# A change to a kernel

A Trainium2 kernel in raw Bass. Each change is traced through the code before it is run; then its result is given, and at the end why.

## The inputs

From the reference program:

~~~python
D_MODEL = 1024
BATCH = 1
SEQ = 256
DEPTH = 1
EPS = 1e-5
ROPE_THETA = 10000.0
GLA_HEADS = 4
GLA_DK = 64
GLA_DV = 128
GLA_GATE_RANK = 16
GLA_GATE_TEMP = 16.0
GLA_CHUNK = 64
GLA_QK = GLA_HEADS * GLA_DK
GLA_V = GLA_HEADS * GLA_DV
DIL_PAIRS = ((128, 1), (512, 4), (2048, 16))
DIL_GROUPS = 3
DIL_HEADS = 4
DIL_HEAD_DIM = 128
DIL_BLOCK = 128
DIL_W = DIL_GROUPS * DIL_HEADS * DIL_HEAD_DIM
DIL_OUT = DIL_HEADS * DIL_HEAD_DIM
N_BRANCHES = 2
MEM_LEN = 256
XATTN_HEADS = 4
XATTN_HEAD_DIM = 128
N_EXPERTS = 32
TOP_K = 4
D_FF = D_MODEL
SWIGLU_ALPHA = 1.702
SWIGLU_LIMIT = 7.0
MOE_BLOCK = 256
IN_SIZES = (GLA_QK, GLA_QK, GLA_V, GLA_V, GLA_GATE_RANK, DIL_W, DIL_W, DIL_W)
D_IN = 2 * GLA_QK + 2 * GLA_V + GLA_GATE_RANK + 3 * DIL_W
kernel_name = "hybrid_gla_dilated_moe_block"
~~~

The reference program's inputs, by name, type and shape:

~~~text
x: float32 [1, 256, 1024]
mem: float32 [1, 256, 1024]
positions: int32 [1, 256]
norm1_g: float32 [1, 1024]
w_in: float32 [1, 1024, 6160]
w_gla_a2: float32 [1, 16, 256]
b_gla_a2: float32 [1, 256]
gla_norm_g: float32 [1, 512]
w_branch_gla: float32 [1, 512, 1024]
w_branch_dil: float32 [1, 512, 1024]
w_branch_gate: float32 [1, 1024, 2048]
b_branch_gate: float32 [1, 2048]
w_mix_out: float32 [1, 1024, 1024]
norm2_g: float32 [1, 1024]
mem_norm_g: float32 [1, 1024]
w_xq: float32 [1, 1024, 512]
w_xkv: float32 [1, 1024, 1024]
w_xo: float32 [1, 512, 1024]
norm3_g: float32 [1, 1024]
w_router: float32 [1, 1024, 32]
b_router: float32 [1, 32]
w_gate: float32 [1, 32, 1024, 1024]
b_gate: float32 [1, 32, 1024]
w_up: float32 [1, 32, 1024, 1024]
b_up: float32 [1, 32, 1024]
w_down: float32 [1, 32, 1024, 1024]
b_down: float32 [1, 32, 1024]
final_norm_g: float32 [1024]
~~~

## The kernel

This version passes the check below. Parts that the changes do not touch are left out, as marked.

~~~python
from contextlib import ExitStack
import numpy as np
import concourse.bass as bass
from concourse import mybir
F32 = mybir.dt.float32
F16 = mybir.dt.float16
I32 = mybir.dt.int32
U32 = mybir.dt.uint32
ALU = mybir.AluOpType
ACT = mybir.ActivationFunctionType
AX = mybir.AxisListType.X
P = 128
T = 256
TT = T // P
D = 1024
C = D // P
M = 256
EPS = 1e-5
DK = 64
GH = 4
DH = 128
NG = 3
NH = 4
SUB = 32
NSUB = P // SUB
E = 32
TOPK = 4
SLOTS = 64
EG = 4
GROUPS = E // EG
ROUNDS = T // SLOTS
LIMIT = 7.0
ALPHA = 1.702
NEG = -1.0e30
GLA_SCALE = DK ** -0.5
ATT_SCALE = DH ** -0.5
TWO_PI_HI = 6.28125
TWO_PI_LO = 2 * np.pi - TWO_PI_HI
MAGIC = 12582912.0
UNIT = 4096
NSLOT = 8
EARLY = 3
BANKS = 8
HALVES = ["q_g", "k_g", "v_g0", "v_g1", "r_g0", "r_g1"]
# ... lines 45 to 47 left out
HALF = 2048
WS = 64.0
FILLS = ["vec"] + [f"x_T{i}" for i in range(4)] + ["q_g", "k_g", "alr", "v_g0", "v_g1", "r_g0", "r_g1", "lg"]
# ... lines 51 to 71 left out
LAST_FILL = {k: k for k in HALVES if k in FILLS}
LAST_FILL.update({"gla0": "bg1", "dil0": "bd1", "gla1": "bg3", "dil1": "bd3", "xv1": "xv11", "xo0": "xo01", "xo1": "xo11"})
_N = FILLS.index("f_T0")
BANK = {f: i % BANKS if i < _N else (i - _N) % 4 for i, f in enumerate(FILLS)}
TURN = {f: sum(BANK[e] == BANK[f] for e in FILLS[:i]) for i, f in enumerate(FILLS)}
USES = [sum(BANK[f] == b for f in FILLS) for b in range(BANKS)]
def _program(nc, A, out):
    ctx = ExitStack()
    with ctx:
        def sb(name, shape, dt=F32):
            return ctx.enter_context(nc.sbuf_tensor(name, shape, dt))
        def sem(name):
            return ctx.enter_context(nc.semaphore(name))
# ... lines 85 to 110 left out
        def region(r, at, *shape):
            n = int(np.prod(shape))
            v = r[:, at:at + n]
            if len(shape) == 1:
                return v
            names = "abcdef"[:len(shape)]
            return v.rearrange(f"p ({' '.join(names)}) -> p {' '.join(names)}",
                               **{k: s for k, s in zip(names[1:], shape[1:])})
# ... lines 119 to 121 left out
        kr = region(ring, at + 3072, NG * 2, 2, T)
        vd = region(ring, at + 6144, TT, NG * NH * DH)
        brows = region(ring, at + 6144, 2, D)
        kS = region(ring, at + 9216, 2, TT, NSUB, P)
        S = region(ring, at + 11264, 2, 9 * P)
        rot = region(ring, at + 11264, 2, 2, T)
        PT = region(ring, at + 13568, 2, NG, 3 * P)
        B = region(ring, at + 13568, 2, T)
# ... lines 130 to 137 left out
        def parts(r, at, chunks):
            return r[:, at:at + chunks * T].bitcast(F16).rearrange("p (k c t) -> p k c t", k=2, c=chunks)
        def paired(u):
            return cut[u % EARLY].rearrange("p k (i c n) -> p k i c n", i=2, c=C)
        def rotary_cut(u, part, i):
            src = raw[u % EARLY].rearrange("p (c i n) -> p c i n", c=2 * C, i=2)
            dst = cut[u % EARLY].rearrange("p k (i c n) -> p k i c n", i=2, c=2 * C)
            return dst[:, part, i], src[:, :, i]
# ... lines 146 to 148 left out
        memx = region(reg_m, 0, TT, D)
# ... lines 150 to 158 left out
        w2 = region(reg_g, 2304, T)
        w_alr = region(reg_g, 2560, C, 16)
# ... lines 161 to 183 left out
        xq = region(reg_l, 0, NH, T)
# ... lines 185 to 189 left out
        pos_i = region(reg_l, 512, T).bitcast(I32)
        invf = region(reg_l, 768, 1)
# ... lines 192 to 195 left out
        idx_f = region(reg_l, 2064, TT, TOPK)
        top = region(reg_l, 2080, TT, 8)
        g4 = region(reg_l, 2096, TT, TOPK)
        logit = region(reg_l, 2112, TT, E)
        pt = [ctx.enter_context(nc.psum_tensor(f"bank{b}", [P, 512], F32)) for b in range(BANKS)]
        ld_x = [sem(f"ld_x{t}") for t in range(TT)]
        ld_mem, ld_small, ld_alr, ld_route, ld_late, ld_brows, consts = (sem(n) for n in
            ("ld_mem", "ld_small", "ld_alr", "ld_route", "ld_late", "ld_brows", "consts"))
        half_ld = [sem(f"half_ld{s}") for s in range(EARLY)]
        w_high, w_low = sem("w_high"), sem("w_low")
        x_high = sem("x_high")
        alr_cut = sem("alr_cut")
        late_ld = [sem(f"late_ld{s}") for s in range(NSLOT)]
        gu_half, dn_half = sem("gu_half"), sem("dn_half")
        full = [sem(f"full{b}") for b in range(BANKS)]
        free = [sem(f"free{b}") for b in range(BANKS)]
        dve_chain, act_chain, pool_chain = sem("dve_chain"), sem("act_chain"), sem("pool_chain")
        norm_ss, norm_xn = sem("norm_ss"), sem("norm_xn")
# ... lines 214 to 230 left out
        def take(eng, name):
            eng.wait_ge(full[BANK[name]], TURN[name] + 1)
            return pt[BANK[name]]
        def emptied(eng, name):
            eng.wait_ge(free[BANK[name]], TURN[name] + 1)
        def chain(eng, s):
            count = [0]
            def link(ins):
                count[0] += 1
                ins.then_inc(s, 1)
                eng.wait_ge(s, count[0])
            return link
        def bc(ap, n):
            return ap.unsqueeze(2).to_broadcast([ap.shape[0], ap.shape[1], n])
        def mid(ap, n):
            return ap.unsqueeze(1).to_broadcast([ap.shape[0], n, ap.shape[1]])
        OFF_QG, OFF_VG, OFF_RG, OFF_AL, OFF_QD = 0, 512, 1024, 1536, 1552
        w_in = A["w_in"][0].rearrange("(c p) n -> p c n", p=P)
# ... lines 249 to 253 left out
        SRC = {"q_g": w_in[:, :, OFF_QG:OFF_QG + 256], "k_g": w_in[:, :, OFF_QG + 256:OFF_VG]}
# ... lines 255 to 270 left out
        def expert_groups(eng, body):
            with eng.Fori(0, GROUPS) as n:
                body(n, n)
            eng.wait_ge(over_ready, 1)
            more = eng.value_load(over[0:1, 0:1], min_val=0, max_val=1)
            with eng.If(more > 0):
                with eng.Fori(1, ROUNDS) as r:
                    if eng.engine == nc.vector.engine:
                        next_round(eng, r)
                    with eng.Fori(0, GROUPS) as n:
                        body(n, r * GROUPS + n)
                eng.nop()
        @block.sync
        def _(sp):
            xt_src = A["x"][0].rearrange("(t p) d -> p t d", p=P)
            for t in range(TT):
                sp.dma_start(h[:, t, :], xt_src[:, t, :]).then_inc(ld_x[t], 16)
            for u, name in enumerate(HALVES):
                if u >= EARLY:
                    sp.wait_ge(w_low, u - EARLY + 1)
                sp.dma_start(raw[u % EARLY].rearrange("p (c n) -> p c n", n=SRC[name].shape[2]), SRC[name])\
                    .then_inc(half_ld[u % EARLY], 16)
            mats = [A[k][0].rearrange("e (p c) n -> e p (c n)", c=C) for k in ("w_gate", "w_up", "w_down")]
            ORDER = ((0, 0), (1, 0), (0, 1), (1, 1), (2, 0), (2, 1))
            def load(v, e, m, half):
                s = v % NSLOT
                src = mats[m][bass.ds(e, 1), :, half * UNIT:(half + 1) * UNIT]
                sp.dma_start(slot[s], src.rearrange("e p n -> p (e n)")).then_inc(late_ld[s], 16)
            per = 6 * EG
            LEFT = (gu_half, gu_half, h_full, h_full, dn_half, y_full)
            def slot_left(v, e0):
                sp.wait_ge(LEFT[(v - NSLOT) % 6], e0 + ((v - NSLOT) // 6 + 1))
            for v in range(per):
                if v == 0:
                    sp.wait_ge(w_low, len(HALVES))
                elif v == 1:
                    take(sp, "xo11")
                elif v == EARLY:
                    take(sp, "pv1")
                elif v >= NSLOT:
                    slot_left(v, 0)
                load(v, v // 6, *ORDER[v % 6])
            def body(n, k):
                for v in range(per):
                    slot_left(v, k * EG)
                    load(v, n * EG + v // 6, *ORDER[v % 6])
            with sp.Fori(1, GROUPS) as n:
                body(n, n)
            sp.wait_ge(over_ready, 1)
            more = sp.value_load(over[0:1, 0:1], min_val=0, max_val=1)
            with sp.If(more > 0):
                with sp.Fori(1, ROUNDS) as r:
                    with sp.Fori(0, GROUPS) as n:
                        body(n, r * GROUPS + n)
                sp.nop()
            for t in range(TT):
                sp.wait_ge(fin_ready, t + 1)
                sp.dma_start(out[0, t * P:(t + 1) * P, :], out_sb[:, t, :]).then_inc(stored, 16)
            sp.wait_ge(stored, 16 * TT)
        SMALL = 16 * 9
        @block.gpsimd
        def _(pool):
            link = chain(pool, pool_chain)
            roots = [0]
            def root(a, b):
                roots[0] += 1
                pool.wait_ge(root_asked, roots[0])
                pool.tensor_tensor(st[:, a:b], st[:, a:b], neg_half[:, 0:b - a], ALU.pow).then_inc(root_done, 1)
            link(pool.memset(ident[:], 0.0))
            pool.affine_select(out=ident[:], in_=ident[:], compare_op=ALU.not_equal, fill=1.0, base=0,
                               pattern=[[-1, P]], channel_multiplier=1).then_inc(consts, 1)
            link(pool.memset(neg_half[:], -0.5))
            root(0, 2)
            link(pool.memset(tri16[:], 1.0 / 16))
            pool.affine_select(out=tri16[:], in_=tri16[:], compare_op=ALU.is_ge, fill=0.0, base=0,
                               pattern=[[1, P]], channel_multiplier=-1).then_inc(consts, 1)
            link(pool.memset(tri_s[:], 1.0))
            pool.affine_select(out=tri_s[:], in_=tri_s[:], compare_op=ALU.is_gt, fill=0.0, base=0,
                               pattern=[[1, P]], channel_multiplier=-1).then_inc(consts, 1)
            pool.memset(ones[:], 1.0).then_inc(consts, 1)
            pool.memset(alr[0:32, :], 1.0).then_inc(consts, 1)
            pool.memset(kS, 0.0).then_inc(consts, 1)
            pool.iota(iota_s[:], pattern=[[1, SLOTS]], base=0, channel_multiplier=0,
                      allow_small_or_imprecise_dtypes=True).then_inc(consts, 1)
            pool.iota(iota_e[:], pattern=[[1, E]], base=0, channel_multiplier=0,
                      allow_small_or_imprecise_dtypes=True).then_inc(consts, 1)
            pool.iota(diff_i, pattern=[[1, P]], base=T, channel_multiplier=-1).then_inc(consts, 1)
            pool.dma_start(w_rt[:], A["w_router"][0].rearrange("(p c) e -> p c e", c=C)).then_inc(ld_route, 16)
            pool.dma_start(b_rt[:], A["b_router"]).then_inc(ld_route, 16)
            pool.dma_start(g3[:], A["norm3_g"][0].rearrange("(p c) -> p c", c=C)).then_inc(ld_route, 16)
            link(pool.memset(masks[:, 0:2, :], 0.0))
            pool.affine_select(out=masks[:, 0, :], in_=masks[:, 0, :], compare_op=ALU.is_ge, fill=NEG, base=0,
                               pattern=[[1, P]], channel_multiplier=-1).then_inc(masks_ready, 1)
            pool.wait_ge(mod_ready, 1)
            for m in (1, 3, 5):
                pool.affine_select(out=masks[:, m, :], in_=masks[:, m, :], compare_op=ALU.is_ge, fill=NEG,
                                   base=0, pattern=[[-1, P]], channel_multiplier=1).then_inc(masks_ready, 1)
            root(2, 4)
            root(8, 12)
            root(12, 16)
            root(4, 6)
            take(pool, "xo11")
            pool.dma_start(b_dn[0:E, :], A["b_down"][0]).then_inc(ld_late, 16)
            pool.dma_start(gfin, A["final_norm_g"].rearrange("(a n) -> a n", a=1).to_broadcast([P, D]))\
                .then_inc(ld_late, 16)
            root(6, 8)
            pool.wait_ge(ld_late, 16 * 2)
            root(56, 57)
            root(58, 59)
        @block.scalar
        def _(act):
            link = chain(act, act_chain)
            for name, at_row, n in (("norm1_g", 0, 8), ("mem_norm_g", 8, 8), ("norm2_g", 16, 8),
                                    ("gla_norm_g", 24, 4), ("b_branch_gate", 28, 16)):
                act.dma_start(rows[at_row:at_row + n, :],
                              A[name][0].rearrange("(c p) -> c p", p=P)).then_inc(ld_small, 16)
            act.dma_start(w2[0:16, :], A["w_gla_a2"][0]).then_inc(ld_small, 16)
            act.dma_start(w2[16:17, :], A["b_gla_a2"]).then_inc(ld_small, 16)
            act.dma_start(invf, A["inv_freq"]).then_inc(ld_small, 16)
            act.dma_start(pos_i, A["positions"].to_broadcast([P, T])).then_inc(ld_small, 16)
            act.dma_start(w_alr, w_in[:, :, OFF_AL:OFF_AL + 16]).then_inc(ld_alr, 16)
            for i, k in enumerate(("b_gate", "b_up")):
                act.dma_start(brows[0:E, i, :], A[k][0]).then_inc(ld_brows, 16)
            act.dma_start(memx, A["mem"][0].rearrange("(t p) d -> p t d", p=P)).then_inc(ld_mem, 16)
            def copy(dst, src):
                return act.activation(dst, src, ACT.Copy)
            def unscaled(dst, src):
                return act.activation(dst, src, ACT.Copy, scale=1 / WS)
            def free_bank(name):
                return free[BANK[name]]
            halves = [0]
            def cut_ahead(name):
                while halves[0] < min(HALVES.index(name) + 3, len(HALVES)):
                    u = halves[0]
                    halves[0] += 1
                    act.wait_ge(half_ld[u % EARLY], 16 * (u // EARLY + 1))
                    if u >= EARLY:
                        take(act, LAST_FILL[HALVES[u - EARLY]])
                    if HALVES[u][:3] in ("q_d", "k_d"):
                        for i in range(2):
                            dst, src = rotary_cut(u, 0, i)
                            ins = act.activation(dst, src, ACT.Copy, scale=WS)
                    else:
                        ins = act.activation(cut[u % EARLY][:, 0, :], raw[u % EARLY], ACT.Copy, scale=WS)
                    ins.then_inc(w_high, 1)
            def high(dst, src, scale):
                act.activation(dst, src, ACT.Copy, scale=scale).then_inc(x_high, 1)
            def high_T(prefix, q, dst, gain):
                b = take(act, f"{prefix}{q}")
                for i in range(2):
                    high(dst[:, 0, 2 * q + i, :], b[:, i * T:(i + 1) * T], gain[:, 2 * q + i:2 * q + i + 1])
            def squares(norm, src, junk, t, part, n):
                act.activation(junk[:, t, part * n:(part + 1) * n], src[:, t, part * n:(part + 1) * n], ACT.Square,
                               accum_out=ssq[:, norm, t, part:part + 1]).then_inc(norm_ss, 1)
            for t in range(TT):
                act.wait_ge(ld_x[t], 16)
                squares(0, h, xn, t, 0, D)
            cut_ahead("q_g")
            emptied(act, "vec")
            for q in range(4):
                high_T("x_T", q, aT, vT[:, 0:8])
            for i in range(2):
                act.wait_ge(trig_in, i + 1)
                act.activation(cs[:, i, :], trig[:, 2, :], ACT.Sin).then_inc(trig_out, 1)
            for name, dst in (("q_g", qg), ("k_g", kg)):
                cut_ahead(name)
                b = take(act, name)
                if name == "q_g":
                    act.wait_ge(trig_in, 2)
                unscaled(dst.rearrange("p a b -> p (a b)"), b[:]).then_inc(free_bank(name), 1)
            act.wait_ge(ld_alr, 16)
            act.activation(w_alr16[:, 0], w_alr, ACT.Copy, scale=WS).then_inc(alr_cut, 1)
            b = take(act, "alr")
            act.wait_ge(consts, 9)
            act.activation(alr[0:16, :], b[0:16, 0:T], ACT.Copy, scale=1 / WS).then_inc(free_bank("alr"), 1)
            act.wait_ge(masks_ready, 1)
            act.wait_ge(mod_ready, 1)
            def two_tiles(b):
                return b[:].rearrange("p (t n) -> p t n", t=TT)
# ... lines 450 to 461 left out
            act.activation(lnz, lnz, ACT.Ln, bias=1.0).then_inc(ln_ready, 1)
            for g in range(NG):
                for a in range(2):
                    cut_ahead(f"q_d{g}{a}")
            b = take(act, "cum")
            copy(B.rearrange("p a b -> p (a b)"), b[:]).then_inc(free_bank("cum"), 1)
            act.wait_ge(anchors, 1)
            for fc in range(2):
                for t in range(TT):
                    cut_ahead(f"k_d{fc}{t}")
                    for i in range(NSUB):
                        a0 = t * P + i * SUB
                        act.activation(qS[:, fc, a0:a0 + SUB], B[:, fc, a0:a0 + SUB], ACT.Exp,
                                       bias=st[:, 16 + fc * 8 + t * 4 + i:17 + fc * 8 + t * 4 + i])
                        act.activation(kS[:, fc, t, i, 0:(i + 1) * SUB], B[:, fc, t * P:t * P + (i + 1) * SUB],
                                       ACT.Exp, scale=-1.0, bias=B[:, fc, a0 + SUB // 2:a0 + SUB // 2 + 1])
                act.activation(kX[:, fc, :], B[:, fc, 0:P], ACT.Exp, scale=-1.0, bias=B[:, fc, P - 1:P])
            act.activation(qX, B[:, :, P:T], ACT.Exp).then_inc(gla_exp, 1)
            act.wait_ge(ld_mem, 16)
            for t in range(TT):
                squares(1, memx, xn, t, 0, D)
            for a in range(2):
                cut_ahead(f"k_d2{a}")
            for g in range(NG):
                for a in range(2):
                    cut_ahead(f"v_d{g}{a}")
                    b = take(act, f"v_d{g}{a}")
                    o = g * 512 + a * 256
                    unscaled(vd[:, :, o:o + 256], two_tiles(b)).then_inc(free_bank(f"v_d{g}{a}"), 1)
# ... lines 491 to 498 left out
            def softmax_exp(hd):
                act.wait_ge(s_ready, hd + 1)
                for t, (c0, c1) in enumerate(((0, 3 * P), (3 * P, 9 * P))):
                    act.activation(S[:, hd % 2, c0:c1], S[:, hd % 2, c0:c1], ACT.Exp, scale=ATT_SCALE,
                                   bias=st[:, 36 + 2 * (hd % 2) + t:37 + 2 * (hd % 2) + t],
                                   accum_out=st[:, 40 + 2 * (hd % 2) + t:41 + 2 * (hd % 2) + t]).then_inc(s_exp, 1)
            def probs_T(hd):
                for g in range(2):
                    b = take(act, f"pt{hd}{g}")
                    copy(PT[:, hd % 2, g, :], b[:, 0:3 * P]).then_inc(free_bank(f"pt{hd}{g}"), 1)
            def branch_gates(q):
                cut_ahead(f"eg{q}")
                b = take(act, f"eg{q}")
                for i in range(2):
                    c = 2 * q + i
                    ins = act.activation(gates[:, c, :], b[:, i * T:(i + 1) * T], ACT.Tanh, scale=0.5 / WS,
                                         bias=vT[:, 28 + c:29 + c])
                ins.then_inc(free_bank(f"eg{q}"), 1)
            def out_T(a):
                b = take(act, f"pv{a}")
                high(odT[:, 0, 2 * a:2 * a + 2, :].rearrange("p a b -> p (a b)"), b[:], 1.0)
# ... lines 520 to 530 left out
            def x_keys(a):
                cut_ahead(f"xk{a}")
                b = take(act, f"xk{a}")
                unscaled(xk[:, 2 * a:2 * a + 2, :].rearrange("p a b -> p (a b)"), b[:])\
                    .then_inc(free_bank(f"xk{a}"), 1)
# ... lines 536 to 553 left out
            for q in range(4):
                high_T("c_T", q, aT, vT[:, 16:24])
            cut_ahead("xv1")
            def x_values(t):
                b = take(act, f"xv1{t}")
                unscaled(xv[:, t, 256:512], b[:, 0:256]).then_inc(free_bank(f"xv1{t}"), 1)
            def x_queries(a):
                cut_ahead(f"xq{a}")
                b = take(act, f"xq{a}")
                unscaled(xq[:, 2 * a:2 * a + 2, :].rearrange("p a b -> p (a b)"), b[:])\
                    .then_inc(free_bank(f"xq{a}"), 1)
            x_values(0)
            x_queries(0)
            x_values(1)
            def x_exp(hd):
                act.wait_ge(xs_max, hd + 1)
                b = pt[BANK[f"xs{hd}"]]
                for t in range(TT):
                    act.activation(xP[:, hd % 2, t, :], b[:, t * M:(t + 1) * M], ACT.Exp, scale=ATT_SCALE,
                                   bias=st[:, 44 + 2 * (hd % 2) + t:45 + 2 * (hd % 2) + t],
                                   accum_out=st[:, 48 + 2 * (hd % 2) + t:49 + 2 * (hd % 2) + t])\
                        .then_inc(xs_exp if t == 0 else free_bank(f"xs{hd}"), 1)
            def x_probs_T(hd):
                b = take(act, f"xt{hd}")
                copy(xPT[:, hd % 2].rearrange("p a b -> p (a b)"), b[:]).then_inc(free_bank(f"xt{hd}"), 1)
            def x_out_T(a):
                b = take(act, f"xpv{a}")
                high(oxT[:, 0, 2 * a:2 * a + 2, :].rearrange("p a b -> p (a b)"), b[:], 1.0)
# ... lines 582 to 592 left out
            for n in range(2):
                for t in range(TT):
                    emptied(act, f"xo{n}{t}")
                    squares(3, h, xn, t, n, 512)
            act.wait_ge(ld_route, 48)
            act.wait_ge(top_ready, 1)
            for t in range(TT):
# ... lines 600 to 626 left out
        LINKS = 2 + 3 * 2 * EG
        def next_round(dve, r):
            dve.wait_ge(round_chain, r)
            dve.tensor_scalar(place, place, -float(SLOTS), None, ALU.add).then_inc(round_chain, 1)
            dve.wait_ge(round_chain, r + 1)
            dve.memset(st[:, 62:63], 0.0)
        @block.vector
        def _(dve):
            link = chain(dve, dve_chain)
            roots = [0]
            def rsqrt_mean(dst, src, n):
                dve.tensor_scalar(dst, src, 1.0 / n, EPS, ALU.mult, ALU.add).then_inc(root_asked, 1)
                roots[0] += 1
                dve.wait_ge(root_done, roots[0])
            def free_bank(name):
                return free[BANK[name]]
            squared, halves, highs = [0], [0], [0]
            def cut_ahead(name):
                while halves[0] < min(HALVES.index(name) + 3, len(HALVES)):
                    u = halves[0]
                    halves[0] += 1
                    dve.wait_ge(w_high, u + 1)
                    if HALVES[u][:3] in ("q_d", "k_d"):
                        for i in range(2):
                            dst, src = rotary_cut(u, 1, i)
                            ins = dve.scalar_tensor_tensor(dst, src, WS, rotary_cut(u, 0, i)[0],
                                                           ALU.mult, ALU.subtract)
                    else:
                        ins = dve.scalar_tensor_tensor(cut[u % EARLY][:, 1, :], raw[u % EARLY], WS,
                                                       cut[u % EARLY][:, 0, :], ALU.mult, ALU.subtract)
                    ins.then_inc(w_low, 1)
            def low(dst, src, scale, hi):
                highs[0] += 1
                dve.wait_ge(x_high, highs[0])
                return dve.scalar_tensor_tensor(dst, src, scale, hi, ALU.mult, ALU.subtract)
            def low_T(prefix, q, dst, gain):
                b = take(dve, f"{prefix}{q}")
                highs[0] += 1
                for i in range(2):
                    c = 2 * q + i
                    highs[0] -= i
                    ins = low(dst[:, 1, c, :], b[:, i * T:(i + 1) * T], gain[:, c:c + 1], dst[:, 0, c, :])
                ins.then_inc(free_bank(f"{prefix}{q}"), 1)
            def normed(norm, nparts, src, dst, at):
                squared[0] += TT * nparts
                dve.wait_ge(norm_ss, squared[0])
                if nparts == 1:
                    rsqrt_mean(st[:, at:at + 2], ssq[:, norm, :, 0], D)
                else:
                    link(dve.reduce_sum(st[:, at:at + 2], ssq[:, norm, :, 0:nparts], AX))
                    rsqrt_mean(st[:, at:at + 2], st[:, at:at + 2], D)
                for t in range(TT):
                    dve.tensor_scalar(dst(t), src(t), st[:, at + t:at + t + 1], None, ALU.mult)\
                        .then_inc(norm_xn, 1)
            normed(0, 1, lambda t: h[:, t, :], lambda t: xn[:, t, :], 0)
            b = take(dve, "vec")
            dve.tensor_copy(vT[:, 0:24], b[:, 0:24])
            dve.tensor_scalar(vT[:, 24:28], b[:, 24:28], 0.5 / WS, None, ALU.mult)
            dve.tensor_scalar(vT[:, 28:44], b[:, 28:44], 0.5, None, ALU.mult).then_inc(free_bank("vec"), 1)
            emptied(dve, "vec")
            cut_ahead("q_g")
            for q in range(4):
                low_T("x_T", q, aT, vT[:, 0:8])
            dve.wait_ge(ld_small, SMALL)
            link(dve.tensor_copy(trig[:, 1, :], pos_i))
            link(dve.tensor_scalar(trig[:, 0, :], trig[:, 1, :], invf, None, ALU.mult))
            for i, phase in enumerate((np.pi / 2, 0.0)):
                link(dve.tensor_scalar(trig[:, 1, :], trig[:, 0, :], float(0.5 / np.pi), float(phase * 0.5 / np.pi),
                                       ALU.mult, ALU.add))
                link(dve.tensor_scalar(trig[:, 1, :], trig[:, 1, :], MAGIC, None, ALU.add))
# ... lines 697 to 707 left out
            dve.scalar_tensor_tensor(w_alr16[:, 1], w_alr, WS, w_alr16[:, 0], ALU.mult, ALU.subtract)\
                .then_inc(alr_cut, 1)
            dve.wait_ge(consts, 9)
            dve.wait_ge(masks_ready, 1)
            for m, d in ((2, 4), (4, 16)):
# ... lines 713 to 729 left out
            dve.scalar_tensor_tensor(la.rearrange("p a b -> p (a b)"), b[:], 0.0,
                                     lnz.rearrange("p a b -> p (a b)"), ALU.min, ALU.subtract)\
                .then_inc(free_bank("lg"), 1)
            def rotary(name, dst, before):
                if before:
                    emptied(dve, before)
                cut_ahead(name)
                b = take(dve, name)
                ps = b[:].rearrange("p (a b) -> p a b", a=2)
                dve.tensor_tensor(rot[:, 0], ps, mid(cs[:, 0, :], 2), ALU.mult)
                link(dve.tensor_tensor(rot[:, 1], ps, mid(cs[:, 1, :], 2), ALU.mult))
                dve.tensor_tensor(dst[:, 0, :], rot[:, 0, 0, :], rot[:, 1, 1, :], ALU.subtract)
                dve.tensor_tensor(dst[:, 1, :], rot[:, 0, 1, :], rot[:, 1, 0, :], ALU.add)\
                    .then_inc(free_bank(name), 1)
# ... lines 744 to 746 left out
            for g in range(NG):
                for a in range(2):
                    rotary(f"q_d{g}{a}", qr[:, 2 * g + a], before)
                    before = f"q_d{g}{a}"
            b = take(dve, "bias")
            dve.tensor_copy(bT[:].rearrange("p a c e -> p (a c e)"), b[:]).then_inc(free_bank("bias"), 1)
            emptied(dve, "cum")
            dve.tensor_scalar(st[:, 16:32].rearrange("p (f i) -> p f i", f=2),
                              B[:, :, SUB // 2::SUB], -1.0, None, ALU.mult).then_inc(anchors, 1)
            for a in range(2):
                rotary(f"k_d0{a}", kr[:, a], before)
                before = f"k_d0{a}"
            dve.wait_ge(gla_exp, 1)
            emptied(dve, "q_g")
            emptied(dve, "k_g")
            dve.scalar_tensor_tensor(qS, qS, 16 * GLA_SCALE, qg, ALU.mult, ALU.mult)
            dve.scalar_tensor_tensor(qX, qX, GLA_SCALE, qg[:, :, P:T], ALU.mult, ALU.mult)
            dve.tensor_tensor(kX, kX, kg[:, :, 0:P], ALU.mult)
            for t in range(TT):
                for i in range(NSUB):
                    n = (i + 1) * SUB
                    ins = dve.tensor_tensor(kS[:, :, t, i, 0:n], kS[:, :, t, i, 0:n], kg[:, :, t * P:t * P + n],
                                            ALU.mult)
            ins.then_inc(gla_qk, 1)
            for g in range(1, NG):
                for a in range(2):
                    rotary(f"k_d{g}{a}", kr[:, 2 * g + a], before)
                    before = f"k_d{g}{a}"
            for hd in range(GH):
                cut_ahead(f"v_d{hd // 2}{hd % 2}")
                b = take(dve, f"gs{hd}")
                dve.tensor_tensor(scT[:, hd, 0:2 * P].rearrange("p (a b) -> p a b", a=2),
                                  b[:, 0:2 * P].rearrange("p (a b) -> p a b", a=2), mid(tri16[:], 2), ALU.mult)
                dve.tensor_copy(scT[:, hd, 2 * P:3 * P], b[:, 2 * P:3 * P]).then_inc(free_bank(f"gs{hd}"), 1)
            normed(1, 1, lambda t: memx[:, t, :], lambda t: memx[:, t, :], 2)
            for q in range(4):
                low_T("m_T", q, memT, vT[:, 8:16])
            for a in range(2):
                cut_ahead(f"v_d2{a}")
            for t in range(TT):
                dve.wait_ge(go_ss, 4 * t + 4)
# ... lines 788 to 815 left out
            def probs(hd):
                i = hd % 2
                dve.wait_ge(s_exp, 2 * hd + 2)
                link(dve.reciprocal(st[:, 40 + 2 * i:42 + 2 * i], st[:, 40 + 2 * i:42 + 2 * i]))
                dve.tensor_scalar(S[:, i, 0:3 * P], S[:, i, 0:3 * P], st[:, 40 + 2 * i:41 + 2 * i], None, ALU.mult)
                dve.tensor_scalar(S[:, i, 3 * P:9 * P], S[:, i, 3 * P:9 * P], st[:, 41 + 2 * i:42 + 2 * i], None,
                                  ALU.mult).then_inc(s_prob, 1)
            def probs_T(hd):
                b = take(dve, f"pt{hd}2")
                dve.tensor_copy(PT[:, hd % 2, 2, :], b[:, 0:3 * P]).then_inc(free_bank(f"pt{hd}2"), 1)
            def out_low(name, dst, a):
                b = take(dve, name)
                low(dst[:, 1, 2 * a:2 * a + 2, :].rearrange("p a b -> p (a b)"), b[:], 1.0,
                    dst[:, 0, 2 * a:2 * a + 2, :].rearrange("p a b -> p (a b)")).then_inc(free_bank(name), 1)
# ... lines 830 to 863 left out
            for q in range(4):
# ... lines 865 to 867 left out
                dve.scalar_tensor_tensor(hh, b[:].rearrange("p (t n) -> p t n", t=TT), 1 / WS, hh, ALU.mult, ALU.add)\
                    .then_inc(free_bank(f"mix{q}"), 1)
            normed(2, 4, lambda t: h[:, t, :], lambda t: xn[:, t, :], 4)
            cut_ahead("xv0")
            for q in range(4):
                low_T("c_T", q, aT, vT[:, 16:24])
            for name in ("xv1", "xq0"):
                cut_ahead(name)
            def x_max(hd):
                i = hd % 2
                b = take(dve, f"xs{hd}")
                m = st[:, 32 + 2 * i:34 + 2 * i]
                link(dve.reduce_max(m, b[:].rearrange("p (a b) -> p a b", a=2), AX))
                dve.tensor_scalar(st[:, 44 + 2 * i:46 + 2 * i], m, -ATT_SCALE, None, ALU.mult)\
                    .then_inc(xs_max, 1)
            def x_prob(hd):
                i = hd % 2
                dve.wait_ge(xs_exp, hd + 1)
                emptied(dve, f"xs{hd}")
                link(dve.reciprocal(st[:, 48 + 2 * i:50 + 2 * i], st[:, 48 + 2 * i:50 + 2 * i]))
                for t in range(TT):
                    ins = dve.tensor_scalar(xP[:, i, t, :], xP[:, i, t, :], st[:, 48 + 2 * i + t:49 + 2 * i + t],
                                            None, ALU.mult)
                ins.then_inc(xs_prob, 1)
            x_max(0)
            x_max(1)
            cut_ahead("xq1")
            for hd in range(NH):
                x_prob(hd)
                if hd + 2 < NH:
                    x_max(hd + 2)
                if hd == 2:
                    out_low("xpv0", oxT, 0)
            out_low("xpv1", oxT, 1)
            for n in range(2):
                cut_ahead(f"xo{n}")
# ... lines 904 to 908 left out
            normed(3, 2, lambda t: h[:, t, :].rearrange("p (q c) -> p c q", c=C), lambda t: f[:, t], 6)
            dve.wait_ge(ld_route, 48)
            for q in range(4):
                b = take(dve, f"f_T{q}")
# ... lines 913 to 945 left out
                def link2(ins):
                    count[0] += 1
                    ins.then_inc(moe_chain, 1)
                    dve.wait_ge(moe_chain, k * LINKS + count[0])
# ... lines 950 to 990 left out
            for t in range(TT):
# ... lines 992 to 995 left out
                if t == 0:
                    dve.wait_ge(ld_late, 16 * 2)
                for i in range(2):
                    ins = dve.scalar_tensor_tensor(out_sb[:, t, i * 512:(i + 1) * 512], pt[4 + 2 * t + i][:], v,
# ... lines 1000 to 1002 left out
        def _(pe):
            mm = pe.matmul
            def fill(name):
                if TURN[name]:
                    pe.wait_ge(free[BANK[name]], TURN[name])
                return pt[BANK[name]]
            def filled(ins, name):
                ins.then_inc(full[BANK[name]], 1)
            def weights(name):
                u = HALVES.index(name)
                pe.wait_ge(w_low, u + 1)
                return cut[u % EARLY].rearrange("p k (c n) -> p k c n", n=SRC[name].shape[2])
            PASSES = ((0, 0), (0, 1), (1, 0))
            def feature_major(name, w, rhs, nk, col=0):
                b = fill(name)
                for i in range(2):
                    o = col + i * P
                    for c in range(nk):
                        for k, (pw, px) in enumerate(PASSES):
                            ins = mm(b[:, i * T:(i + 1) * T], w[:, pw, c, o:o + P], rhs[:, px, c, :],
                                     start=(c == 0 and k == 0), stop=(c == nk - 1 and k == 2))
                filled(ins, name)
            def token_major(name, w, lhs, nk, tiles, n):
                b = fill(name)
                for i, t in enumerate(tiles):
                    for c in range(nk):
                        for k, (pw, px) in enumerate(PASSES):
                            ins = mm(b[:, i * n:(i + 1) * n], lhs[:, px, c, t * P:(t + 1) * P], w[:, pw, c, 0:n],
                                     start=(c == 0 and k == 0), stop=(c == nk - 1 and k == 2))
                filled(ins, name)
            def norm_transposes(prefix, src, count):
                pe.wait_ge(norm_xn, count)
                for q in range(4):
                    b = fill(f"{prefix}{q}")
                    for i in range(2):
                        for t in range(TT):
                            ins = pe.transpose(b[:, i * T + t * P:i * T + (t + 1) * P], src(t, 2 * q + i), ident[:])
                    filled(ins, f"{prefix}{q}")
            pe.wait_ge(consts, 1)
            pe.wait_ge(ld_small, SMALL)
            b = fill("vec")
            filled(pe.transpose(b[:, 0:44], rows[0:44, :], ident[0:44, 0:44]), "vec")
            norm_transposes("x_T", lambda t, c: xn[:, t, c * P:(c + 1) * P], 2)
            for q in range(4):
                emptied(pe, f"x_T{q}")
            for k in ("q_g", "k_g"):
                feature_major(k, weights(k), aT, C)
            pe.wait_ge(consts, 9)
            pe.wait_ge(alr_cut, 2)
            b = fill("alr")
            for c in range(C):
                for k, (pw, px) in enumerate(PASSES):
                    ins = mm(b[0:16, 0:T], w_alr16[:, pw, c, :], aT[:, px, c, :], start=(c == 0 and k == 0),
                             stop=(c == C - 1 and k == 2))
            filled(ins, "alr")
            for k in ("v_g0", "v_g1", "r_g0", "r_g1"):
                token_major(k, weights(k), aT, C, (0, 1), 256)
            b = fill("lg")
            emptied(pe, "alr")
            for t in range(TT):
                ins = mm(b[:, t * T:(t + 1) * T], alr[0:17, t * P:(t + 1) * P], w2[0:17, :], start=True, stop=True)
            filled(ins, "lg")
            def rotary_halves(name):
                pe.wait_ge(w_low, HALVES.index(name) + 1)
                w = paired(HALVES.index(name))
                b = fill(name)
                for i in range(2):
                    for c in range(C):
                        for k, (pw, px) in enumerate(PASSES):
                            ins = mm(b[:, i * T:(i + 1) * T], w[:, pw, i, c, :], aT[:, px, c, :],
                                     start=(c == 0 and k == 0), stop=(c == C - 1 and k == 2))
                filled(ins, name)
            for g in range(NG):
                for a in range(2):
                    rotary_halves(f"q_d{g}{a}")
            pe.wait_ge(ld_brows, 32)
            b = fill("bias")
            for k in range(2):
# ... lines 1081 to 1094 left out
            def v_dil(g, a):
                token_major(f"v_d{g}{a}", weights(f"v_d{g}{a}"), aT, C, (0, 1), 256)
# ... lines 1097 to 1121 left out
                def one(dst, g, t):
                    for j in range(2):
                        ins = mm(dst, qr[hp, 2 * g + a, j, t * P:(t + 1) * P], kr[hp, 2 * g + a, j, 0:(t + 1) * P],
                                 start=(j == 0), stop=(j == 1))
                    return ins
# ... lines 1127 to 1136 left out
            def dil_transposes(hd):
                pe.wait_ge(s_prob, hd + 1)
                for g in range(NG):
                    b = fill(f"pt{hd}{g}")
                    for i, c0 in enumerate((g * P, 3 * P + g * T, 3 * P + g * T + P)):
                        ins = pe.transpose(b[:, i * P:(i + 1) * P], S[:, hd % 2, c0:c0 + P], ident[:])
                    filled(ins, f"pt{hd}{g}")
            def dil_out(a):
                b = fill(f"pv{a}")
                for i in range(2):
                    hd = 2 * a + i
                    for g in range(NG):
                        emptied(pe, f"pt{hd}{g}")
                        mm(b[:, i * T:(i + 1) * T], vd[:, 0, g * 512 + hd * P:g * 512 + (hd + 1) * P],
                           PT[:, i, g, 0:T], start=(g == 0), stop=False)
                    for g in range(NG):
                        ins = mm(b[:, i * T + P:(i + 1) * T], vd[:, 1, g * 512 + hd * P:g * 512 + (hd + 1) * P],
                                 PT[:, i, g, T:3 * P], start=False, stop=(g == NG - 1))
                filled(ins, f"pv{a}")
# ... lines 1156 to 1201 left out
            def x_scores(hd):
                emptied(pe, f"xq{hd // 2}")
                b = fill(f"xs{hd}")
                for t in range(TT):
                    ins = mm(b[:, t * M:(t + 1) * M], xq[:, hd, t * P:(t + 1) * P], xk[:, hd, :], start=True,
                             stop=True)
                filled(ins, f"xs{hd}")
            def x_transposes(hd):
                pe.wait_ge(xs_prob, hd + 1)
                b = fill(f"xt{hd}")
                for s in range(2):
                    for t in range(TT):
                        ins = pe.transpose(b[:, s * T + t * P:s * T + (t + 1) * P],
                                           xP[:, hd % 2, t, s * P:(s + 1) * P], ident[:])
                filled(ins, f"xt{hd}")
            def x_out(a):
                b = fill(f"xpv{a}")
                for i in range(2):
                    hd = 2 * a + i
                    emptied(pe, f"xt{hd}")
                    for s in range(2):
                        ins = mm(b[:, i * T:(i + 1) * T], xv[:, s, hd * P:(hd + 1) * P], xPT[:, i, s, :],
                                 start=(s == 0), stop=(s == 1))
                filled(ins, f"xpv{a}")
# ... lines 1226 to 1252 left out
            norm_transposes("f_T", lambda t, c: f[:, t, c, :], 8)
            pe.wait_ge(ld_route, 48)
            b = fill("rt")
            mm(b[:, 0:TT * E], ones[0:1, :], mid(b_rt[:], TT), start=True, stop=False)
# ... lines 1257 to 1302 left out
                def loaded(v):
                    pe.wait_ge(late_ld[v % NSLOT], k * (16 * per // NSLOT) + 16 * (v // NSLOT + 1))
                    return slot[v % NSLOT].rearrange("p (c n) -> p c n", n=D)
# ... lines 1306 to 1341 left out
            expert_groups(pe, body)
            pe.wait_ge(ld_late, 16 * 2)
            for t in range(TT):
                for n in range(2):
                    mm(acc[t][n][:], gateT[0:E, t * P:(t + 1) * P], b_dn[0:E, n * 512:(n + 1) * 512],
                       start=False, stop=True).then_inc(acc_full, 1)
_INS = ['x', 'mem', 'positions', 'norm1_g', 'w_in', 'w_gla_a2', 'b_gla_a2', 'gla_norm_g', 'w_branch_gla',
# ... lines 1349 to 1351 left out
def kernel(**inputs):
# ... lines 1353 to 1355 left out
    arrays, A = {}, {}
    freq = np.float32(10000.0) ** (-np.arange(64, dtype=np.float32) / np.float32(64))
    inputs["inv_freq"] = np.concatenate([freq, freq]).reshape(128, 1).astype(np.float32)
    for name in _INS + ["inv_freq"]:
        a = np.ascontiguousarray(inputs[name])
        arrays[f"in_{name}"] = a
        A[name] = nc.dram_tensor(f"in_{name}", a.shape, mybir.dt.from_np(a.dtype), kind="ExternalInput").ap()
    out = nc.dram_tensor("out_0", (1, T, D), F32, kind="ExternalOutput").ap()
# ... lines 1364 to 1367 left out
~~~

## The check

Each version is built for the chip and then run in the instruction-level simulator with its race detector on. The run must end, and the outputs must be finite and agree with the reference within bounds. A version can fail by a data race, a semaphore race, a deadlock, NaN or inf, wrong values, a read of memory that it has not written, or a refusal by the build. The simulator fills memory that was never written with NaN and refuses most reads of bytes that still belong to an earlier tile.

## Change 1, to the kernel above

~~~diff
--- before.py
+++ after.py
@@ -199,8 +199,8 @@
         logit = region(reg_l, 2112, TT, E)
         pt = [ctx.enter_context(nc.psum_tensor(f"bank{b}", [P, 512], F32)) for b in range(BANKS)]
         ld_x = [sem(f"ld_x{t}") for t in range(TT)]
-        ld_mem, ld_small, ld_alr, ld_route, ld_late, ld_brows, consts = (sem(n) for n in
-            ("ld_mem", "ld_small", "ld_alr", "ld_route", "ld_late", "ld_brows", "consts"))
+        ld_mem, ld_rows, ld_small, ld_alr, ld_route, ld_late, ld_brows, consts = (sem(n) for n in
+            ("ld_mem", "ld_rows", "ld_small", "ld_alr", "ld_route", "ld_late", "ld_brows", "consts"))
         half_ld = [sem(f"half_ld{s}") for s in range(EARLY)]
         w_high, w_low = sem("w_high"), sem("w_low")
         x_high = sem("x_high")
@@ -327,7 +327,6 @@
                 sp.wait_ge(fin_ready, t + 1)
                 sp.dma_start(out[0, t * P:(t + 1) * P, :], out_sb[:, t, :]).then_inc(stored, 16)
             sp.wait_ge(stored, 16 * TT)
-        SMALL = 16 * 9
         @block.gpsimd
         def _(pool):
             link = chain(pool, pool_chain)
@@ -340,6 +339,11 @@
             pool.affine_select(out=ident[:], in_=ident[:], compare_op=ALU.not_equal, fill=1.0, base=0,
                                pattern=[[-1, P]], channel_multiplier=1).then_inc(consts, 1)
             link(pool.memset(neg_half[:], -0.5))
+            pool.dma_start(w2[0:16, :], A["w_gla_a2"][0]).then_inc(ld_small, 16)
+            pool.dma_start(w2[16:17, :], A["b_gla_a2"]).then_inc(ld_small, 16)
+            pool.dma_start(invf, A["inv_freq"]).then_inc(ld_small, 16)
+            pool.dma_start(pos_i, A["positions"].to_broadcast([P, T])).then_inc(ld_small, 16)
+            pool.dma_start(w_alr, w_in[:, :, OFF_AL:OFF_AL + 16]).then_inc(ld_alr, 16)
             root(0, 2)
             link(pool.memset(tri16[:], 1.0 / 16))
             pool.affine_select(out=tri16[:], in_=tri16[:], compare_op=ALU.is_ge, fill=0.0, base=0,
@@ -355,6 +359,9 @@
             pool.iota(iota_e[:], pattern=[[1, E]], base=0, channel_multiplier=0,
                       allow_small_or_imprecise_dtypes=True).then_inc(consts, 1)
             pool.iota(diff_i, pattern=[[1, P]], base=T, channel_multiplier=-1).then_inc(consts, 1)
+            for i, k in enumerate(("b_gate", "b_up")):
+                pool.dma_start(brows[0:E, i, :], A[k][0]).then_inc(ld_brows, 16)
+            pool.dma_start(memx, A["mem"][0].rearrange("(t p) d -> p t d", p=P)).then_inc(ld_mem, 16)
             pool.dma_start(w_rt[:], A["w_router"][0].rearrange("(p c) e -> p c e", c=C)).then_inc(ld_route, 16)
             pool.dma_start(b_rt[:], A["b_router"]).then_inc(ld_route, 16)
             pool.dma_start(g3[:], A["norm3_g"][0].rearrange("(p c) -> p c", c=C)).then_inc(ld_route, 16)
@@ -383,15 +390,7 @@
             for name, at_row, n in (("norm1_g", 0, 8), ("mem_norm_g", 8, 8), ("norm2_g", 16, 8),
                                     ("gla_norm_g", 24, 4), ("b_branch_gate", 28, 16)):
                 act.dma_start(rows[at_row:at_row + n, :],
-                              A[name][0].rearrange("(c p) -> c p", p=P)).then_inc(ld_small, 16)
-            act.dma_start(w2[0:16, :], A["w_gla_a2"][0]).then_inc(ld_small, 16)
-            act.dma_start(w2[16:17, :], A["b_gla_a2"]).then_inc(ld_small, 16)
-            act.dma_start(invf, A["inv_freq"]).then_inc(ld_small, 16)
-            act.dma_start(pos_i, A["positions"].to_broadcast([P, T])).then_inc(ld_small, 16)
-            act.dma_start(w_alr, w_in[:, :, OFF_AL:OFF_AL + 16]).then_inc(ld_alr, 16)
-            for i, k in enumerate(("b_gate", "b_up")):
-                act.dma_start(brows[0:E, i, :], A[k][0]).then_inc(ld_brows, 16)
-            act.dma_start(memx, A["mem"][0].rearrange("(t p) d -> p t d", p=P)).then_inc(ld_mem, 16)
+                              A[name][0].rearrange("(c p) -> c p", p=P)).then_inc(ld_rows, 16)
             def copy(dst, src):
                 return act.activation(dst, src, ACT.Copy)
             def unscaled(dst, src):
@@ -399,8 +398,8 @@
             def free_bank(name):
                 return free[BANK[name]]
             halves = [0]
-            def cut_ahead(name):
-                while halves[0] < min(HALVES.index(name) + 3, len(HALVES)):
+            def cut_ahead(name, ahead=2):
+                while halves[0] < min(HALVES.index(name) + ahead + 1, len(HALVES)):
                     u = halves[0]
                     halves[0] += 1
                     act.wait_ge(half_ld[u % EARLY], 16 * (u // EARLY + 1))
@@ -425,10 +424,11 @@
             for t in range(TT):
                 act.wait_ge(ld_x[t], 16)
                 squares(0, h, xn, t, 0, D)
-            cut_ahead("q_g")
+            cut_ahead("q_g", 0)
             emptied(act, "vec")
             for q in range(4):
                 high_T("x_T", q, aT, vT[:, 0:8])
+            cut_ahead("q_g")
             for i in range(2):
                 act.wait_ge(trig_in, i + 1)
                 act.activation(cs[:, i, :], trig[:, 2, :], ACT.Sin).then_inc(trig_out, 1)
@@ -468,7 +468,8 @@
             act.wait_ge(anchors, 1)
             for fc in range(2):
                 for t in range(TT):
-                    cut_ahead(f"k_d{fc}{t}")
+                    if not (fc and t):
+                        cut_ahead(f"k_d{fc}{t}")
                     for i in range(NSUB):
                         a0 = t * P + i * SUB
                         act.activation(qS[:, fc, a0:a0 + SUB], B[:, fc, a0:a0 + SUB], ACT.Exp,
@@ -478,10 +479,10 @@
                 act.activation(kX[:, fc, :], B[:, fc, 0:P], ACT.Exp, scale=-1.0, bias=B[:, fc, P - 1:P])
             act.activation(qX, B[:, :, P:T], ACT.Exp).then_inc(gla_exp, 1)
             act.wait_ge(ld_mem, 16)
-            for t in range(TT):
+            for t, name in enumerate(("k_d11", "k_d20")):
+                cut_ahead(name)
                 squares(1, memx, xn, t, 0, D)
-            for a in range(2):
-                cut_ahead(f"k_d2{a}")
+            cut_ahead("k_d21")
             for g in range(NG):
                 for a in range(2):
                     cut_ahead(f"v_d{g}{a}")
@@ -558,10 +559,10 @@
                 b = take(act, f"xv1{t}")
                 unscaled(xv[:, t, 256:512], b[:, 0:256]).then_inc(free_bank(f"xv1{t}"), 1)
             def x_queries(a):
-                cut_ahead(f"xq{a}")
                 b = take(act, f"xq{a}")
                 unscaled(xq[:, 2 * a:2 * a + 2, :].rearrange("p a b -> p (a b)"), b[:])\
                     .then_inc(free_bank(f"xq{a}"), 1)
+                cut_ahead(f"xq{a}")
             x_values(0)
             x_queries(0)
             x_values(1)
@@ -641,8 +642,8 @@
             def free_bank(name):
                 return free[BANK[name]]
             squared, halves, highs = [0], [0], [0]
-            def cut_ahead(name):
-                while halves[0] < min(HALVES.index(name) + 3, len(HALVES)):
+            def cut_ahead(name, ahead=2):
+                while halves[0] < min(HALVES.index(name) + ahead + 1, len(HALVES)):
                     u = halves[0]
                     halves[0] += 1
                     dve.wait_ge(w_high, u + 1)
@@ -684,10 +685,11 @@
             dve.tensor_scalar(vT[:, 24:28], b[:, 24:28], 0.5 / WS, None, ALU.mult)
             dve.tensor_scalar(vT[:, 28:44], b[:, 28:44], 0.5, None, ALU.mult).then_inc(free_bank("vec"), 1)
             emptied(dve, "vec")
-            cut_ahead("q_g")
+            cut_ahead("q_g", 0)
             for q in range(4):
                 low_T("x_T", q, aT, vT[:, 0:8])
-            dve.wait_ge(ld_small, SMALL)
+            cut_ahead("q_g")
+            dve.wait_ge(ld_small, 16 * 3)
             link(dve.tensor_copy(trig[:, 1, :], pos_i))
             link(dve.tensor_scalar(trig[:, 0, :], trig[:, 1, :], invf, None, ALU.mult))
             for i, phase in enumerate((np.pi / 2, 0.0)):
@@ -753,9 +755,13 @@
             emptied(dve, "cum")
             dve.tensor_scalar(st[:, 16:32].rearrange("p (f i) -> p f i", f=2),
                               B[:, :, SUB // 2::SUB], -1.0, None, ALU.mult).then_inc(anchors, 1)
-            for a in range(2):
-                rotary(f"k_d0{a}", kr[:, a], before)
-                before = f"k_d0{a}"
+            def rotary_keys(g, before):
+                for a in range(2):
+                    rotary(f"k_d{g}{a}", kr[:, 2 * g + a], before)
+                    before = f"k_d{g}{a}"
+                return before
+            before = rotary_keys(0, before)
+            before = rotary_keys(1, before)
             dve.wait_ge(gla_exp, 1)
             emptied(dve, "q_g")
             emptied(dve, "k_g")
@@ -768,17 +774,14 @@
                     ins = dve.tensor_tensor(kS[:, :, t, i, 0:n], kS[:, :, t, i, 0:n], kg[:, :, t * P:t * P + n],
                                             ALU.mult)
             ins.then_inc(gla_qk, 1)
-            for g in range(1, NG):
-                for a in range(2):
-                    rotary(f"k_d{g}{a}", kr[:, 2 * g + a], before)
-                    before = f"k_d{g}{a}"
+            rotary_keys(2, before)
+            normed(1, 1, lambda t: memx[:, t, :], lambda t: memx[:, t, :], 2)
             for hd in range(GH):
                 cut_ahead(f"v_d{hd // 2}{hd % 2}")
                 b = take(dve, f"gs{hd}")
                 dve.tensor_tensor(scT[:, hd, 0:2 * P].rearrange("p (a b) -> p a b", a=2),
                                   b[:, 0:2 * P].rearrange("p (a b) -> p a b", a=2), mid(tri16[:], 2), ALU.mult)
                 dve.tensor_copy(scT[:, hd, 2 * P:3 * P], b[:, 2 * P:3 * P]).then_inc(free_bank(f"gs{hd}"), 1)
-            normed(1, 1, lambda t: memx[:, t, :], lambda t: memx[:, t, :], 2)
             for q in range(4):
                 low_T("m_T", q, memT, vT[:, 8:16])
             for a in range(2):
@@ -871,8 +874,7 @@
             cut_ahead("xv0")
             for q in range(4):
                 low_T("c_T", q, aT, vT[:, 16:24])
-            for name in ("xv1", "xq0"):
-                cut_ahead(name)
+            cut_ahead("xv1")
             def x_max(hd):
                 i = hd % 2
                 b = take(dve, f"xs{hd}")
@@ -891,9 +893,11 @@
                 ins.then_inc(xs_prob, 1)
             x_max(0)
             x_max(1)
-            cut_ahead("xq1")
+            cut_ahead("xq0")
             for hd in range(NH):
                 x_prob(hd)
+                if hd == 0:
+                    cut_ahead("xq1")
                 if hd + 2 < NH:
                     x_max(hd + 2)
                 if hd == 2:
@@ -1039,7 +1043,7 @@
                             ins = pe.transpose(b[:, i * T + t * P:i * T + (t + 1) * P], src(t, 2 * q + i), ident[:])
                     filled(ins, f"{prefix}{q}")
             pe.wait_ge(consts, 1)
-            pe.wait_ge(ld_small, SMALL)
+            pe.wait_ge(ld_rows, 16 * 5)
             b = fill("vec")
             filled(pe.transpose(b[:, 0:44], rows[0:44, :], ident[0:44, 0:44]), "vec")
             norm_transposes("x_T", lambda t, c: xn[:, t, c * P:(c + 1) * P], 2)
@@ -1058,6 +1062,7 @@
             for k in ("v_g0", "v_g1", "r_g0", "r_g1"):
                 token_major(k, weights(k), aT, C, (0, 1), 256)
             b = fill("lg")
+            pe.wait_ge(ld_small, 16 * 3)
             emptied(pe, "alr")
             for t in range(TT):
                 ins = mm(b[:, t * T:(t + 1) * T], alr[0:17, t * P:(t + 1) * P], w2[0:17, :], start=True, stop=True)
~~~

### Trace

1. The diff, in order:
   - Semaphores: `ld_rows` is added.
   - `SMALL = 16 * 9` is removed.
   - Pool: four DMAs counted on `ld_small` (two into `w2`, then `invf`, `pos_i`) and one on `ld_alr` are issued before `root(0, 2)`. The `brows` and `memx` DMAs are issued after the constants.
   - ACT: those DMAs are removed; five `rows` DMAs count on `ld_rows`.
   - ACT and DVE `cut_ahead` gain `ahead=2`. The first call uses 0, and a full call follows the `x_T` work.
   - ACT: the `k_d11` cut moves behind `gla_exp`, and `k_d11`/`k_d20` interleave with the memx squares. The `xq` cut moves behind its evacuation.
   - DVE: the small wait becomes `ld_small, 16 * 3`. Rotary `k_d1*` moves ahead of the `gla_exp` wait, `normed(1, ...)` moves ahead of the `gs` banks, and the `xq0`/`xq1` cuts move later.
   - PE: the first wait becomes `ld_rows, 16 * 5`, and `ld_small, 16 * 3` is added before `lg`.

2. `ld_rows`. The ACT loop has five tuples, each ending in `.then_inc(ld_rows, 16)`, so the total is 80. PE waits for `16 * 5` = 80 before it transposes `rows[0:44, :]`. The pieces are rows 0-7, 8-15, 16-23, 24-27 and 28-43, which is 44 rows. Only the full sum meets this wait, so the order in which the five complete does not matter. Closed.

3. `ld_small`. The increments are now:
   - `pool.dma_start(w2[0:16, :], ...)`: 16
   - `pool.dma_start(w2[16:17, :], ...)`: 16
   - `pool.dma_start(invf, ...)`: 16
   - `pool.dma_start(pos_i, ...)`: 16

   The sum is 64. The old constant was 16 * 9 = 144, from five row DMAs and these same four, and 144 - 80 = 64. Both new waits ask for 48, so the constant is one DMA short.

4. Can 48 stand for a known set of three DMAs? No wait lies between the four issues; `root(0, 2)` comes only after them. The Trainium skill's DMA page says that descriptors on different engines are not ordered, that even on one queue an earlier write may not be finished when a later one is, and that a wait on a semaphore shared by two DMAs in flight can be filled by the later one's early engine completions. With four in flight, 48 may come from any three, or from parts of all four (12 engines of each, for instance). Different increments can therefore meet the wait.

5. What is read behind it? On DVE, `dve.wait_ge(ld_small, 16 * 3)` is followed by `dve.tensor_copy(trig[:, 1, :], pos_i)` and then a `tensor_scalar` with `invf` as scalar. The `pos_i` DMA is issued last and moves 128 x 256 elements, so it is the likeliest missing piece. Nothing else printed on DVE orders it: the earlier waits are on `norm_ss`, `root_done`, bank semaphores, `w_high` and `x_high`. `root_done` is incremented by a Pool instruction behind the DMA issue, and issue is not completion. On PE, `w2[0:17]` is read for `lg` behind the same kind of wait, with either `w2` piece possibly missing. The fault is real at both waits.

6. Could timing hide it? The DVE wait stands behind the `x_T` cuts, so all 64 may have arrived and the numbers could come out right. The race detector judges the ordering, however. A count of 48 out of four unordered increments of 16 is ambiguous whatever the arrival time.

7. `ld_alr`. ACT waits for 16 before `act.activation(w_alr16[:, 0], w_alr, ...)`, with one incrementing DMA, so that closes. DVE reads `w_alr` behind left-out lines 697 to 707; whether they hold a wait is not shown.

8. `ld_brows` and `ld_mem`. Two DMAs give 32 against `pe.wait_ge(ld_brows, 32)`. One gives 16 against `act.wait_ge(ld_mem, 16)`. `brows` lies in `ring` at `at + 6144` to `at + 8192`, and the Pool memset of `kS` starts at `at + 9216`, so they are disjoint. Nothing moved there collides.

9. First cut. ACT `cut_ahead("q_g", 0)` runs u = 0 only, and the full call then runs u = 1 and 2. DVE mirrors this with `w_high` 1, then 2 and 3. Sync loads of u = 0..2 need no wait. PE `weights("q_g")` needs `w_low` 1, and `k_g` needs 2, which DVE issues after the `x_T` lows. Those lows need only PE transposes and ACT highs. No cycle.

10. The moved `k_d11` cut. DVE `rotary("k_d11")` now waits for the high part of `k_d21` before the `gla_exp` wait. ACT produces that part in `cut_ahead("k_d11")`, after the exponentials. Those need `anchors`, which DVE issued before `rotary_keys(0, before)`, and ACT's `k_d00`, `k_d01` and `k_d10` cut calls between them. The cut takes fill `k_d10`. The old ACT also took `k_d10` before issuing `gla_exp`, so PE's fill of `k_d10` cannot sit behind `gla_qk`. DVE also takes `k_d11` before `gla_qk`. PE's place for that fill is in left-out lines 1081 to 1121, so this one point stays open.

11. memx norm. The first square follows the `k_d11` cut and the second follows the `k_d20` cut. DVE `normed(1, ...)` waits for both through `norm_ss` before overwriting memx. `root(2, 4)` precedes `root(8, 12)` in Pool order, and normed(1) still asks before the `go_ss` work. Closed.

12. The late `xq` cuts. DVE `cut_ahead("xv1")` reaches two halves further, covering `xq0` and `xq1` in the order the calls suggest. So the ACT takes of `xq0` and `xq1` do not depend on the later DVE cuts. `x_max(0)` and `x_max(1)` need only the scores. `x_prob(0)` needs `xs_exp`, from ACT after its queries. The printed lines show no cycle; the full `HALVES` list is left out.

13. Weighing. The certain fault on every schedule is the 48-wait on a semaphore fed by four unordered DMAs totalling 64. DVE meets it first, at the trig preparation, and PE meets it again at `lg`. Its consequence is an unordered read of `pos_i`, which a checker could name a data race instead. The ambiguity sits in the wait itself and comes before the read, so a semaphore race is the first forecast and a data race the second. The open PE order of step 10 ranks below both, since it lies later and is unseen.

Verdict before the run: it fails with a semaphore race (chance of passing: 4 in 100).

### Result

The version failed with a semaphore race.

~~~text
SemaphoreRace: DVE (I-1145) waits for semaphore $104 ld_small >= 48, which can be met by Pool (I-432) (incremented it to 16), Pool (I-433) (incremented it to 32), Pool (I-434) (incremented it to 48) and also by Pool (I-433) (incremented it to 32), Pool (I-434) (incremented it to 48), Pool (I-435) (incremented it to 64): on hardware the wait may pass after either.
~~~

## Why change 1 failed

Another version passed the same check. Against the failing version:

~~~diff
--- before.py
+++ after.py
@@ -689,7 +689,7 @@
             for q in range(4):
                 low_T("x_T", q, aT, vT[:, 0:8])
             cut_ahead("q_g")
-            dve.wait_ge(ld_small, 16 * 3)
+            dve.wait_ge(ld_small, 16 * 4)
             link(dve.tensor_copy(trig[:, 1, :], pos_i))
             link(dve.tensor_scalar(trig[:, 0, :], trig[:, 1, :], invf, None, ALU.mult))
             for i, phase in enumerate((np.pi / 2, 0.0)):
@@ -1062,7 +1062,7 @@
             for k in ("v_g0", "v_g1", "r_g0", "r_g1"):
                 token_major(k, weights(k), aT, C, (0, 1), 256)
             b = fill("lg")
-            pe.wait_ge(ld_small, 16 * 3)
+            pe.wait_ge(ld_small, 16 * 4)
             emptied(pe, "alr")
             for t in range(TT):
                 ins = mm(b[:, t * T:(t + 1) * T], alr[0:17, t * P:(t + 1) * P], w2[0:17, :], start=True, stop=True)
~~~

The change moves four DMAs to Pool, each ending in `.then_inc(ld_small, 16)`: the two into `w2`, then `invf` and `pos_i`. Together they raise `ld_small` to 64. The new waits, `dve.wait_ge(ld_small, 16 * 3)` and `pe.wait_ge(ld_small, 16 * 3)`, stop at 48. No wait stands between the four issues, so the four may complete in any order. The message shows it: 48 is met by I-432, I-433 and I-434, and also by I-433, I-434 and I-435.

The deciding rule, from the message and the DMA page of the Trainium skill: a wait below the full sum of DMAs in flight on one semaphore does not say which have landed. The old kernel was protected by `SMALL = 16 * 9`, the full sum of its nine DMAs.

Both repaired lines ask for `16 * 4`, the full sum, so either wait now passes only after all four have landed. That is a cure, not a silencing. A chip could be harmed too: DVE could read stale `pos_i` or `invf`, and PE a stale part of `w2`. Which of these would occur is not run.

The trace in hindsight. The forecast was right. Steps 3 and 4 decided it: four increments of 16 make 64, both waits ask for 48, and any three DMAs, or parts of all four, can supply that. The message names the DVE wait, as step 13 expected; the PE wait is not named, but the repair changes it too.

Steps 7, 10 and 12 rested on left-out lines: a possible `ld_alr` wait on DVE, PE's place for the `k_d11` fill, and the full `HALVES` list. The failing result does not settle them. The pass of the repaired version, which keeps those moves, shows no deadlock or race from them in the simulator.

To carry over. When a change splits one DMA semaphore into several or moves its DMAs, recount the increments on each and require every wait that guards the whole set to equal the full sum.
